# A change to a kernel

A Trainium2 kernel in raw Bass. Each change is traced through the code before it is run; then its result is given, and at the end why.

## The inputs

From the reference program:

~~~python
D_MODEL = 1024
BATCH = 1
SEQ = 256
DEPTH = 1
GRID_W = 64
CTX_LEN = 256
ATT_HEADS = 16
ATT_KV_HEADS = 4
ATT_HEAD_DIM = 64
ATT_GROUP = ATT_HEADS // ATT_KV_HEADS
WINDOW = 128
ATT_BLOCK = 128
ROPE_BASE = 10000.0
ATT_SCALE = ATT_HEAD_DIM ** -0.5
ML_HEADS = 4
ML_QK_DIM = 128
ML_V_DIM = 256
ML_CHUNK = 128
D_FF = 2816
CONV_W = 3
EPS = 1e-6
NEG_INF = -1e30
ATT_Q_W = ATT_HEADS * ATT_HEAD_DIM
ATT_KV_W = ATT_KV_HEADS * ATT_HEAD_DIM
ML_QK_W = ML_HEADS * ML_QK_DIM
ML_V_W = ML_HEADS * ML_V_DIM
ML_GATE_W = 2 * 2 * ML_HEADS
IN_SPLITS = (ATT_Q_W, ATT_KV_W, ATT_KV_W, ML_QK_W, ML_QK_W, ML_V_W, ML_V_W, ML_GATE_W, D_MODEL, D_MODEL)
IN_W = ATT_Q_W + 2 * ATT_KV_W + 2 * ML_QK_W + 2 * ML_V_W + ML_GATE_W + 2 * D_MODEL
DEPTH_2 = 2
HEAD_DIM = 64
H_FOX = 8
H_SB = 8
N_HEADS = H_FOX + H_SB
MIX_WIDTH = N_HEADS * HEAD_DIM
ATTN_IN = 3 * MIX_WIDTH + H_FOX
CONV_WIDTH = D_MODEL
CONV_K = 3
FFN_CONV_K = 3
Q_BLOCK = 128
N_ATTN = (DEPTH_2 + 1) // 2
def setup_inputs(seed=0):
    out = dict(first_inputs(seed))
    for name, value in second_inputs(seed + 1).items():
        if name != "x":
            out[name + "_2"] = value
    return out
def setup_inputs(seed=0):
    import zlib
    import numpy as np
    out = dict(_drawn_inputs(seed))
    spreads = {}
    factors = {'norm1_w': 8.0,
     'q_norm_w': 8.0,
     'k_norm_w': 8.0,
     'attn_sink': 8.0,
     'ml_norm_w': 25.28,
     'norm2_w': 7.335,
     'conv_b': 7.72,
     'attn_norm_2': 2.929,
     'fox_q_gain_2': 23.746,
     'fox_k_gain_2': 8.0,
     'sb_q_gain_2': 39.201,
     'sb_k_gain_2': 35.077,
     'conv_norm_2': 8.0,
     'ffn_norm_2': 8.0}
    for name, (base, spread) in spreads.items():
        noise = np.random.default_rng([zlib.crc32(name.encode()), seed]).standard_normal(out[name].shape)
        drawn = base * np.exp(spread * noise) if base else spread * noise
        out[name] = jnp.asarray(drawn.astype(out[name].dtype))
    for name, factor in factors.items():
        out[name] = (out[name] * factor).astype(out[name].dtype)
    return out
~~~

## The kernel

This version passes the check below. Parts that the changes do not touch are left out, as marked.

~~~python
import concourse.bass as bass
from concourse import mybir
from contextlib import ExitStack
import numpy as np
P = 128
D = 1024
KC = D // P
T = 256
HD = 64
FF = 2816
NF = FF // P
RING = 6
NEG = -1e30
EPS = 1e-6
W_IN_JOBS = (["mk"] * 4 + ["mq"] * 4 + ["mv"] * 4 + ["ak"] * 2 + ["mv"] * 4 + ["av"] * 2 + ["aq"] * 8 + ["mo"] * 8
             + ["ga"] * 8 + ["gm"] * 8)
S_BRANCH = len(W_IN_JOBS)
S_FFN1 = S_BRANCH + 3 * KC
S_ATT2 = S_FFN1 + 3 * NF
S_OUT2 = S_ATT2 + 24
S_FFN2 = S_OUT2 + KC
S_CONV = S_FFN2 + 3 * NF
S_FFN3 = S_CONV + 4 * KC
S_END = S_FFN3 + 3 * NF
MOD_FIRST = 2 * KC
# ... lines 26 to 46 left out
STREAM += [("w", s) for s in range(S_BRANCH, S_END)]
RAW_OF_W = {s: r for r, (kind, s) in enumerate(STREAM) if kind == "w"}
RAW_OF_MOD = {n: r for r, (kind, n) in enumerate(STREAM) if kind == "mod"}
# ... lines 50 to 56 stand in the diff
    late = n - held_of(first) + 1
    if i <= late:
        return first + (0 if i == 0 else (ups + 1) * i - 1) + j
    return first + (ups + 1) * late - 1 + ups + ups * (i - late - 1) + j
# ... lines 61 to 64 left out
FFN_LOOPS = (NF - held_of(S_FFN1) - 2) // 2
# ... lines 66 to 81 left out
PC = {}
# ... lines 83 to 86 left out
    PC[_name] = (_at, _at + _w)
    _at += _w
N_PARAMS = _at
# ... lines 90 to 92 left out
A_END = A_WORK + 3584
# ... lines 94 to 96 left out
def build(nc, xc_d, ccol_d, params_d, const_d, const1_d, const2_d, wgate_d, wf_d, stream_d, out_d):
# ... lines 98 to 100 left out
    with ctx:
# ... lines 102 to 106 left out
        whi = sb("whi", [P, RING, 1024], f32r)
        wlo = sb("wlo", [P, RING, 1024], f32r)
        X = sb("X", [P, KC, 2 * T])
        H = sb("H", [P, 4 * KC * T], f32r)
        Hh, Hl = (H[:, 2 * KC * T * i:2 * KC * T * (i + 1)].rearrange("p (k n) -> p k n", k=KC) for i in range(2))
        F = H[:, 0:2 * KC * T].rearrange("p (k h n) -> p k h n", k=KC, h=2)
        Fh, Fl = F[:, :, 0, :], F[:, :, 1, :]
# ... lines 114 to 116 left out
        AR = sb("arena", [P, A_END])
        K0 = sb("k0", [P, C_KEEP])
        KX = sb("kx", [P, C1_N])
        PR = sb("params", [P, N_PARAMS])
        MOD = sb("mod", [P, KC, 2, 2])
        MODB = sb("modb", [P, 4 * KC])
        SC = sb("sc", [P, 2 * KC])
        SM = sb("sm", [P, 352])
# ... lines 125 to 127 left out
        PS = ctx.enter_context(nc.psum_tensor("ps", [P, 8, 512], f32))
# ... lines 129 to 131 left out
        def pr(name, a=0, b=None, rows=slice(None)):
            lo, hi = PC[name]
            return PR[rows, lo + a:(hi if b is None else lo + b)]
        def ar(at, n, rows=slice(None)):
            return AR[rows, at:at + n]
# ... lines 137 to 150 left out
        n_v, n_y, n_t, n_r = (work[:, 512 * i:512 * i + 512] for i in range(4))
        h32 = work[:, 2048:3072].rearrange("p (s t) -> p s t", s=4)
# ... lines 153 to 167 left out
        sc2 = SM[:, 264:272]
        cwb = SM[:, 272:288].rearrange("p (s n) -> p s n", s=2)
# ... lines 170 to 174 left out
        b_scale = SM[:, 344:352]
# ... lines 176 to 189 left out
        blk_done = sem("blk_done")
        mod_used = sem("mod_used")
        mod_sum = sem("mod_sum")
        s_out = sem("out_written")
        def wait_raw(eng, r):
            eng.wait_ge(raw_in[r % RING], 16 * (r // RING + 1))
# ... lines 196 to 208 stand in the diff
            "tr_done", "av_done", "recip_bc", "t_ps", "gates2_ps", "fin_bc", "z_done", "r_done", "sbv_done", "fs_done",
            "ft_done", "fv_done", "sums_out")}
        block = ctx.enter_context(nc.Block())
        LOOPS = {f: FFN_LOOPS for f in FFN_STARTS}
        @block.sync
        def _(sp):
            def load(r, m=None):
# ... lines 216 to 225 left out
                src = stream_d[r] if m is None else stream_d[bass.ds(r + RING * m, 1)].rearrange("a p n -> p (a n)")
# ... lines 227 to 250 left out
        HU = [0, 16, 24, 32, 40, 48]
        @block.gpsimd
        def _(pool):
# ... lines 254 to 259 left out
            def rest(s, m=None):
                pool.wait_ge(hi_done, s + 1 if m is None else s + 1 + RING * m)
                slot, rslot = s % RING, RAW_OF_W[s] % RING
# ... lines 263 to 268 left out
            def x_unit(k):
                pool.tensor_tensor(sq[:, k, :], X[:, k, :], n_r, ALU.mult).then_inc(S["x_unit_pool"], 1)
# ... lines 271 to 308 left out
        for q, kind in enumerate(W_IN_JOBS):
# ... lines 310 to 315 left out
            else:
                bank = q if kind == "mk" else 0 if kind in ("mo", "gm") else len(_own) % 2
# ... lines 318 to 341 left out
            return u // 4, u % 2, (u // 2) % 2
        STEPS = 16
        SCORE_BANKS = [(1, 2), (3, 7)]
# ... lines 345 to 356 stand in the diff
        LAT_AT = [0, 256, 384, 512]
        def p_lat(h):
            return work[:, 768 * (h % 2):768 * (h % 2) + 768]
        def p_ctx(h):
            return work[:, 1536 + 1024 * (h % 2):2560 + 1024 * (h % 2)].rearrange("p (d n) -> p d n", d=2)
        a_P = [work[:, 512 * i:512 * i + 512] for i in range(3)] + [ar(A_QT, 512)]
        a_PT = [x.rearrange("p (h k q n) -> p h k q n", h=2, k=4, q=2) for x in (ar(A_MO, 2048), work[:, 1536:3584])]
        a_R = ar(A_QT + 512, T)
# ... lines 365 to 392 left out
        foxnm, foxsum, foxinv = SM[:, 292:308], SM[:, 308:324], SM[:, 324:340]
        FOX_Q = (slice(0, P), slice(P, P + T))
        def out_rows(n):
            if n >= 6:
                return [x[:, n - 5, :] for x in (Gh, Gl)]
            return [x[:, (n + 4) % KC, :] for x in (Gh, Gl)] if n < 4 else [x[:, n - 4, :] for x in (Fh, Fl)]
        tri = KX[:, C2_TRI:C2_TRI + 128]
        strict = KX[:, C2_MS:C2_MS + 384]
        spread2 = [Gl[0:40, k, :] for k in (0, 3)]
        head_rows = [Gh[0:40, 4, :], Gh[0:40, 5, :], Gl[0:40, 1, :], Gl[0:40, 2, :]]
        def fin_out(i):
# ... lines 404 to 414 stand in the diff
            def mm3(out, lh, ll, rh, rl, start, stop):
                pe.matmul(out, lh, rh, start=start, stop=False, skip_group_check=True)
                pe.matmul(out, lh, rl, start=False, stop=False, skip_group_check=True)
                return pe.matmul(out, ll, rh, start=False, stop=stop, skip_group_check=True)
            def w(s, k):
                return whi[:, s % RING, k * P:(k + 1) * P], wlo[:, s % RING, k * P:(k + 1) * P]
            def product_t(s, out, c0, n, norm=None, att=False):
                for k in range(KC):
                    if att:
# ... lines 424 to 430 stand in the diff
                    if norm is not None and norm >= LATE and k == KC - 3:
                        sumsq(norm, 0, KC - 2)
                if norm is not None and norm >= LATE:
                    sumsq(norm, KC - 2, KC)
            def product_halves(s, bank, norm=None):
                for k in range(KC):
                    if norm is not None:
                        pe.wait_ge(S["hl_done"], HU[norm] + k + 1)
                    wh_, wl_ = w(s, k)
                    pe.matmul(PS[:, bank, :], wh_, F[:, k, :, :].rearrange("p h n -> p (h n)"),
                              start=k == 0, stop=False, skip_group_check=True)
                    mm = pe.matmul(PS[:, bank, T:2 * T], wl_, Fh[:, k, :], start=False, stop=k == KC - 1,
                                   skip_group_check=True)
# ... lines 444 to 449 left out
            def product_n(s, width, k0, at, hi=Hh, lo=Hl):
                for c in range(D // width):
                    k = k0 + c
                    wide = min(width, 512)
                    for half in range(width // wide):
                        cols = slice(width * c + wide * half, width * c + wide * half + wide)
                        wh_, wl_ = whi[:, s % RING, cols], wlo[:, s % RING, cols]
                        for tt, (out, first) in at(half):
                            tok = slice(tt * P, tt * P + P)
                            pe.matmul(out, hi[:, k, tok], wh_, start=k == 0 and first, stop=False,
                                      skip_group_check=True)
                            pe.matmul(out, lo[:, k, tok], wh_, start=False, stop=False, skip_group_check=True)
                            mm = pe.matmul(out, hi[:, k, tok], wl_, start=False, stop=k == KC - 1,
                                           skip_group_check=True)
# ... lines 464 to 479 left out
            def sumsq(n, lo=0, hi=KC):
                for k in range(lo, hi):
                    pe.wait_ge(S["sq_ready"], 8 * n + k + 1)
                    mm = pe.matmul(ss_out(n), ones, sq[:, k, 0:T], start=k == 0, stop=k == KC - 1,
                                   skip_group_check=True)
                    if k == KC - 1:
                        mm.then_inc(S["ss_ready"], 1)
# ... lines 487 to 738 left out
            def att_recips(b):
                pe.wait_ge(S["recip"], b + 1)
                for qt in range(2):
                    for half in range(2):
                        u = 4 * b + 2 * qt + half
                        mm = pe.matmul(PS[HD * half:HD * half + HD, 6, T + P * qt:T + P * qt + P],
                                       rinv[:, u:u + 1].broadcast_to((P, HD)), ident, start=True, stop=True,
                                       skip_group_check=True)
# ... lines 747 to 788 left out
            def ffn(f, norm):
                nf = FFN_STARTS.index(f)
                base = DOWN[f]
                def step(i, m=None):
                    def v(n, per):
                        return n if m is None else n + per * m
                    for j in range(2):
                        s = up_block(f, 2, NF, i, j)
                        if (i, j) == (1, 1) and m is None:
                            pe.wait_ge(S["newton"], norm + 1)
                        pe.wait_ge(rest_done[0], v(REST_COUNT[s], 4))
                        if i >= 2 and j == (1 if f == S_FFN1 else 0):
                            pe.wait_ge(S["down_lo"], v(base + i - 1, 2))
                        elif i >= 2:
                            pe.wait_ge(S["conv"], v(4 * NF * nf + 4 * (i - 2) + 2 * j + 2, 8))
# ... lines 804 to 810 stand in the diff
                            pe.wait_ge(rest_done[1], v(REST_COUNT[s], 2))
                        else:
                            wait_rest(pe, s)
                        pe.wait_ge(S["down_lo"], v(base + i, 2))
# ... lines 815 to 817 left out
                with pe.Fori(0, LOOPS[f]) as m:
                    step(2, m)
                    step(3, m)
# ... lines 821 to 833 stand in the diff
                g, b = i // 4, i % 4
                pe.wait_ge(S["qk_sq"], 10 + i + 1)
                pe.wait_ge(S["evac_v"], v_before + 4)
# ... lines 837 to 887 left out
            def sb_later(h):
                pe.wait_ge(S["sb_sp"], 2 * h + 2)
                pe.wait_ge(S["sb_spm"], h + 1)
                bank = 2 + h % 2
                pe.matmul(PS[:, bank, 0:T], tri, sbS[h % 2][:, 0:T], start=True, stop=False, skip_group_check=True)
                pe.matmul(PS[:, bank, P:T], ones, sbS[h % 2][:, T:T + P], start=False, stop=True,
                          skip_group_check=True)
# ... lines 895 to 1036 left out
        def _(act):
# ... lines 1038 to 1054 left out
            act.wait_ge(S["c_clear"], 1)
            act.activation(c_cols[:, :, 0:2], c_raw.rearrange("p (k v) -> p k v", v=2), ACT.Silu)\
               .then_inc(S["silu_c"], 1)
            act.wait_ge(S["small"], 1)
            def squares(n):
                width = 2 * T if n == 0 else T
                for k in range(KC):
                    if n == 0:
                        if k % 2 == 0:
                            act.wait_ge(s_x[k // 2], 16)
                    else:
# ... lines 1066 to 1084 stand in the diff
            act.wait_ge(S["wg_clear"], 1)
            for d in range(2):
                for g in range(2):
                    at = 64 * g + 32 * d
                    act.activation(wg_raw.rearrange("p (k n) -> p k n", k=KC)[:, :, at:at + 4],
                                   wg_cols.rearrange("p (k n) -> p k n", k=KC)[:, :, 8 * d + 4 * g:8 * d + 4 * g + 4],
                                   ACT.Copy).then_inc(S["wg_put"], 1)
            act.wait_ge(S["wg_put"], 4)
            act.activation(wgh[:, :, :].rearrange("p k n -> p (k n)"), wg_raw, ACT.Copy).then_inc(S["wg_hi"], 1)
            rsqrt_start(0)
# ... lines 1095 to 1099 left out
            for k in range(KC):
                act.wait_ge(S["mod_ready"], k + 1)
                act.wait_ge(*((S["x_unit"], 1) if k == 0 else (S["x_unit_pool"], k)))
                for v in range(2):
                    u = 2 * k + v
                    act.activation(Hh[:, k, v * T:v * T + T], sq[:, k, v * T:v * T + T], ACT.Identity,
                                   bias=MOD[:, k, 0, v:v + 1], scale=SC[:, u:u + 1]).then_inc(S["hh_done"], 1)
# ... lines 1107 to 1110 left out
            def evac(q, split=True, upto=None):
                kind, bank = W_IN_JOBS[q], gp_bank[q]
# ... lines 1113 to 1171 left out
            for h in range(5):
                if h < 4:
# ... lines 1174 to 1178 left out
                    for d in range(2):
                        for c in range(2):
                            r = 32 * d + h
                            act.activation(p_ctx(h)[:, d, T * c:T * c + T], PS[:, 1, T * d:T * d + T], ACT.Exp,
                                           bias=uT[:, 2 + c, r:r + 1]).then_inc(S["ctx_exp"], 1)
# ... lines 1184 to 1230 left out
            for i in range(KC):
                act.wait_ge(S["att_out"], i + 1)
                act.activation(Hh[:, i, 0:T], attT[:, i, :], ACT.Copy).then_inc(S["t_hi"], 1)
            act.preload_act_table_set("sigmoid_and_others")
            act.activation(ar(A_V + 2048, 2048), ar(A_V + 2048, 2048), ACT.Sigmoid).then_inc(S["sig_done"], 1)
            for i in range(KC):
                act.wait_ge(S["mix_y"], 3 * i + 3)
                if 2 <= i < KC - 1:
                    act.wait_ge(blk_done, down_block(S_BRANCH, 2, KC, i - 2) + 1)
                act.activation(held_pair(S_BRANCH, KC, i)[0], PS[:, 4 + 2 * (i % 2), 0:T], ACT.Copy)\
                   .then_inc(S["down_hi"], 1)
                splits_upto(up_block(S_BRANCH, 2, KC, i, 1) + RING)
            splits_upto(S_FFN1 + 3)
# ... lines 1244 to 1261 stand in the diff
                splits_upto(f + 5)
                def step(i, m=None):
                    def v(n, per):
                        return n if m is None else n + per * m
                    def splits(s):
                        if m is None:
# ... lines 1268 to 1270 left out
                    slot = i % 2
                    for j in range(2):
                        tc = TC[slot][j]
                        act.wait_ge(blk_done, v(up_block(f, 2, NF, i, j) + 1, RING))
                        if i >= 2:
                            act.wait_ge(S["down_lo"], v(base + i - 1, 2))
# ... lines 1277 to 1290 stand in the diff
                    act.activation(gated, TC[slot][gate], ACT.Silu).then_inc(S["silu_done"], 1)
                    act.wait_ge(S["h_ff"], v(NF * nf + i + 1, 2))
                    if 2 <= i < NF - 2:
                        act.wait_ge(blk_done, v(down_block(f, 2, NF, i - 2) + 1, RING))
                    act.activation(held_pair(f, NF, i)[0], gated, ACT.Copy).then_inc(S["down_hi"], 1)
# ... lines 1296 to 1301 left out
                    step(3, m)
                nxt[0] += RING * LOOPS[f]
                for i in range(2 + 2 * LOOPS[f], NF):
# ... lines 1305 to 1311 stand in the diff
            act.preload_act_table_set("natural_log_exp_and_others")
            for k in range(KC):
                act.wait_ge(S["x_ready"], 8 + k + 1)
                act.activation(Vh[:, k, :], X[:, k, 0:T], ACT.Copy, scale=pr("anorm", k, k + 1)).then_inc(S["vh_done"], 1)
                act.activation(sq[:, k, 0:T], X[:, k, 0:T], ACT.Square).then_inc(S["sq_ready"], 1)
# ... lines 1317 to 1323 stand in the diff
            def row_rsqrt(g):
                act.wait_ge(S["st_done"], 10 + 4 * g + 4)
                y = PS[0:8, g % 2, T:2 * T]
                act.activation(y, PS[0:8, g % 2, 0:T], ACT.Ln, bias=epsc[0:8], scale=1.0 / HD)\
                   .then_inc(S["row_act"], 1)
                act.wait_ge(S["row_act"], 4 + 2 * g + 1)
                act.activation(y, y, ACT.Exp, scale=-0.5).then_inc(S["row_act"], 1)
            def heads_hi(g):
                act.wait_ge(S["rq_done"], 3 + g)
                act.activation(head_rows[g][0:8, :], PS[0:8, g % 2, T:2 * T], ACT.Copy).then_inc(S["heads_hi"], 1)
# ... lines 1334 to 1434 left out
        def _(dve):
            chain = [0]
            def link(ins):
                chain[0] += 1
                ins.then_inc(S["v_chain"], 1)
                dve.wait_ge(S["v_chain"], chain[0])
# ... lines 1441 to 1456 left out
            def newton(v, y, t, r, ss, scale, ready, wait_y):
                wait_y(1)
                link(dve.tensor_scalar(v, ss, scale, EPS, ALU.mult, ALU.add))
                wait_y(2)
                link(dve.scalar_tensor_tensor(t, v, -0.5, y, ALU.mult, ALU.mult))
                link(dve.tensor_tensor(t, t, y, ALU.mult))
                dve.scalar_tensor_tensor(r, t, 1.5, y, ALU.add, ALU.mult).then_inc(ready, 1)
            mods = [MOD_FIRST]
            def late_mods(upto):
                for n in range(mods[0], upto):
                    r, at = RAW_OF_MOD[n], n - MOD_FIRST
# ... lines 1468 to 1471 left out
            def first_norm():
                for k in range(0, KC, 2):
                    dve.wait_ge(S["sq_ready"], k + 2)
                    dve.tensor_tensor(sq[:, k, :], sq[:, k, :], sq[:, k + 1, :], ALU.add).then_inc(S["sq_sum"], 1)
# ... lines 1476 to 1487 left out
                dve.scalar_tensor_tensor(n_r, ss, 1.5, n_y, ALU.add, ALU.mult).then_inc(S["newton"], 1)
                dve.wait_ge(S["newton"], 1)
                dve.tensor_tensor(sq[:, 0, :], X[:, 0, :], n_r, ALU.mult).then_inc(S["x_unit"], 1)
                mod_finish(0)
                mod_copy(1)
                for k in range(KC):
# ... lines 1494 to 1504 left out
                    for v in range(2):
                        u = 2 * k + v
                        dve.wait_ge(S["hh_done"], u + 1)
                        dve.wait_ge(S["h32_done"], u + 1)
                        dve.tensor_tensor(Hl[:, k, v * T:v * T + T], PS[:, 5, T * v:T * v + T],
                                          Hh[:, k, v * T:v * T + T].bitcast(f32), ALU.subtract)\
                           .then_inc(S["hl_done"], 1)
                    if k + 1 < KC:
                        mod_finish(k + 1)
# ... lines 1514 to 1540 stand in the diff
            dve.wait_ge(S["gates_ps"], 1)
            dve.wait_ge(S["hl_done"], 16)
            dve.tensor_scalar(gt[0:GATE_P], PS[0:GATE_P, 4, :], pr("gateb", rows=slice(0, GATE_P)), None, ALU.add)\
               .then_inc(S["gate_add"], 1)
            link(dve.memset(on, 1.0))
            link(dve.memset(bb, 0.0))
            link(dve.memset(gg, 0.0))
            dve.wait_ge(S["gate_act"], 3)
            dve.wait_ge(S["gate_add"], 1)
            dve.wait_ge(S["evac_a"], N_MK)
# ... lines 1551 to 1566 left out
            dve.tensor_tensor(uu[0:36], gt[0:36], b0[0:36], ALU.subtract).then_inc(S["rows_ready"], 1)
# ... lines 1568 to 1571 left out
            dve.tensor_tensor(NG[0:36, 1, :], NG[0:36, 0, :], b0[0:36, 0:T], ALU.subtract).then_inc(S["em_arg"], 1)
            gains_of_queries()
            def evac(q):
                kind, bank = W_IN_JOBS[q], gp_bank[q]
# ... lines 1576 to 1639 left out
                    dve.scalar_tensor_tensor(r, t, 1.5, y, ALU.add, ALU.mult).then_inc(S["rq_done"], 1)
# ... lines 1641 to 1648 left out
                dve.tensor_tensor(dens, sums, dens, ALU.max).then_inc(S["comb_done"], 1)
# ... lines 1650 to 1728 left out
            for st in range(STEPS + 3):
# ... lines 1730 to 1737 left out
                if 1 <= st <= STEPS:
                    b, _, qt = unit(2 * st - 2)
# ... lines 1740 to 1765 left out
            for i in range(KC):
# ... lines 1767 to 1769 left out
                dve.tensor_tensor(y, pa, gaT[:, i, :], ALU.mult).then_inc(S["mix_y"], 1)
                dve.tensor_tensor(pm, pm, gmT[:, i, :], ALU.mult).then_inc(S["mix_y"], 1)
                dve.wait_ge(S["mix_y"], 3 * i + 2)
                dve.tensor_tensor(pm, pm, y, ALU.add).then_inc(S["mix_y"], 1)
                dve.wait_ge(S["down_hi"], i + 1)
                hi, lo = held_pair(S_BRANCH, KC, i)
                dve.tensor_tensor(lo, pm, hi.bitcast(f32), ALU.subtract).then_inc(S["down_lo"], 1)
            dve.scalar_tensor_tensor(sc2, MODB[:, 16:24], 1.0, pr("norm2"), ALU.add, ALU.mult)\
               .then_inc(S["small"], 1)
            def wait_sums(n, last, k):
                if k < KC - 2:
                    dve.wait_ge(S["sums_out"], 3 * (n - 1) + k // 2 + 1)
                else:
                    dve.wait_ge(blk_done, last + 1)
            def add_to_x(n, last, gate=None):
                for k in range(KC):
                    wait_sums(n, last, k)
                    acc = PS[:, k // 2, (k % 2) * T:(k % 2) * T + T]
                    done = S["fin"] if n == 6 else S["x_ready"]
                    if gate is None:
                        dve.tensor_tensor(X[:, k, 0:T], acc, X[:, k, 0:T], ALU.add).then_inc(done, 1)
# ... lines 1791 to 1820 stand in the diff
                gate = 1 if f == S_FFN1 else 0
                copies = NF * nf
                def rest(s, m=None):
                    dve.wait_ge(hi_done, s + 1 if m is None else s + 1 + RING * m)
                    dve.tensor_tensor(wlo[:, s % RING, :], raw[:, RAW_OF_W[s] % RING, :],
                                      whi[:, s % RING, :].bitcast(f32), ALU.subtract).then_inc(rest_done[1], 1)
                def step(i, m=None):
                    def v(n, per):
                        return n if m is None else n + per * m
                    slot = i % 2
                    if 1 <= i <= NF - held_of(f) and BY_VECTOR[down_block(f, 2, NF, i - 1)]:
# ... lines 1832 to 1853 stand in the diff
                            dve.wait_ge(S["cw_copy"], v(copies + i + 1, 2))
# ... lines 1855 to 1861 stand in the diff
                    h = PS[:, 4 + 2 * slot + gate, 0:T]
                    dve.tensor_tensor(h, h, TC[slot][1 - gate], ALU.mult).then_inc(S["h_ff"], 1)
                    dve.wait_ge(S["down_hi"], v(base + i + 1, 2))
                    hi, lo = held_pair(f, NF, i)
# ... lines 1866 to 1874 stand in the diff
                    step(2, m)
# ... lines 1876 to 1884 stand in the diff
                    wait_sums(2, S_ATT2 - 1, k)
                    dve.scalar_tensor_tensor(X[:, k, 0:T], PS[:, k // 2, (k % 2) * T:(k % 2) * T + T],
                                             MODB[:, 24 + k:25 + k], X[:, k, 0:T], ALU.mult, ALU.add)\
                       .then_inc(S["x_ready"], 1)
                if k >= 1:
                    dve.wait_ge(S["x_ready"], 8 + k)
                    dve.wait_ge(S["vh_done"], k)
                    dve.scalar_tensor_tensor(Vl[:, k - 1, :], X[:, k - 1, 0:T], pr("anorm", k - 1, k),
                                             Vh[:, k - 1, :].bitcast(f32), ALU.mult, ALU.subtract)\
                       .then_inc(S["vl_done"], 1)
# ... lines 1895 to 1928 left out
            def forget_part(n):
# ... lines 1930 to 1938 left out
                    dve.tensor_scalar(fr[4][0:8, :], fr[3][0:8, :], -1.0, None, ALU.mult).then_inc(S["cf_ready"], 1)
                else:
                    rows_r, src = ((cfk, fr[4]), (cfq, fr[3]))[n - 3]
# ... lines 1942 to 1950 left out
                dve.scalar_tensor_tensor(sp, z, 0.0, L, ALU.max, ALU.add).then_inc(S["sb_sp"], 1)
                if h >= 2:
                    dve.wait_ge(S["sb_arg"], h - 1)
                dve.scalar_tensor_tensor(lb, z, 0.0, L, ALU.min, ALU.subtract).then_inc(S["sb_sp"], 1)
# ... lines 1955 to 1957 left out
                dve.tensor_tensor(sp, sp, strict, ALU.mult).then_inc(S["sb_spm"], 1)
# ... lines 1959 to 1991 left out
            dve.tensor_copy(rcol, PS[:, 0, 0:2]).then_inc(S["rc_done"], 1)
# ... lines 1993 to 2016 left out
                    dve.tensor_copy(q2[:, j, :], PS[:, q_bank(j), 0:T]).then_inc(S["evac_v"], 1)
# ... lines 2018 to 2080 left out
                dve.tensor_tensor(lo, b_, hi.bitcast(f32), ALU.subtract).then_inc(S["down_lo"], 1)
# ... lines 2082 to 2096 left out
    at = {up_block(first, m, n, i, j) - first: u[i] for i in range(n) for j, u in enumerate(ups)}
# ... lines 2098 to 2104 left out
    at = np.cumsum([0, 1024, 256, 256, 512, 512, 1024, 1024, 16, 1024, 1024])
# ... lines 2106 to 2149 left out
        lo, hi = PC[name]
# ... lines 2151 to 2159 left out
    for name, src in (("qn", "q_norm_w"), ("kn", "k_norm_w"), ("foxq", "fox_q_gain_2"), ("foxk", "fox_k_gain_2"),
                      ("sbq", "sb_q_gain_2"), ("sbk", "sb_k_gain_2")):
# ... lines 2162 to 2175 left out
    put("cw0", taps(inp["conv_w"][0], 1, (0, 2), inp["conv_b"][0]))
# ... lines 2177 to 2225 left out
~~~

## The check

Each version is built for the chip and then run in the instruction-level simulator with its race detector on. The run must end, and the outputs must be finite and agree with the reference within bounds. A version can fail by a data race, a semaphore race, a deadlock, NaN or inf, wrong values, a read of memory that it has not written, or a refusal by the build. The simulator fills memory that was never written with NaN and refuses most reads of bytes that still belong to an earlier tile.

## Change 1, to the kernel above

~~~diff
--- before.py
+++ after.py
@@ -50,7 +50,7 @@
 def mods_upto(s):
     return MOD_FIRST + sum(MODS_BEHIND_CHUNK) + sum(MODS_BEHIND[:s + 1])
 FFN_STARTS = (S_FFN1, S_FFN2, S_FFN3)
-LATE_STARTS = {S_FFN2 + 2: 3, S_CONV + 2: 4, S_FFN3 + 2: 5}
+LATE_STARTS = {S_FFN1 + 2: 1, S_FFN2 + 2: 3, S_CONV + 2: 4, S_FFN3 + 2: 5}
 def held_of(first):
     return 3 if first == S_BRANCH else 4
 def up_block(first, ups, n, i, j):
@@ -196,13 +196,13 @@
         def wait_rest(eng, s):
             eng.wait_ge(rest_done[BY_VECTOR[s]], REST_COUNT[s])
         S = {n: sem(n) for n in (
-            "silu_c", "half_out", "vh_done", "vl_done", "rc_ps", "rc_done", "c_clear", "blank", "wg_clear", "wg_put", "sq_ready", "sq_sum", "y0_done", "hh_done", "wg_hi", "evac_a", "gate_act", "em_done", "qk_sq",
+            "silu_c", "half_out", "bias1", "shift_hi", "vh_done", "vl_done", "rc_ps", "rc_done", "c_clear", "blank", "wg_clear", "wg_put", "sq_ready", "sq_sum", "y0_done", "hh_done", "wg_hi", "evac_a", "gate_act", "em_done", "qk_sq",
             "row_act", "ctx_exp", "lat_exp", "ml_sq", "ml_act", "att_exp", "sink_act", "recip_out", "sig_done", "t_hi",
             "down_hi", "centre", "silu_done", "f_act", "sb_l", "sb_w", "fox_exp", "t2_hi", "cu_c", "mix_t",
-            "x_ready", "half_sum", "x_unit", "x_unit_pool", "b_scale", "newton", "h32_done", "hl_done", "small", "mod_ready", "evac_v", "gate_add", "gate_lf",
-            "rows_ready", "em_arg", "ut_ready", "row_v", "rq_done", "arg_done", "pmul_done", "comb_done",
+            "x_ready", "half_sum", "x_unit", "x_unit_pool", "b_scale", "newton", "h32_done", "hl_done", "small", "mod_ready", "evac_v", "gate_add",
+            "rows_ready", "em_arg", "ut_ready", "rq_done", "arg_done", "pmul_done", "comb_done",
             "ml_norm", "qk_fin", "mask_ready", "att_max", "pt_done", "sink_sum", "recip", "att_out", "ml_m32", "t_lo",
-            "mix_y", "down_lo", "scaled", "conv", "h_ff", "cw_copy", "f_add", "f_lf", "cf_ready", "sb_sp", "sb_spm",
+            "mix_y", "down_lo", "scaled", "conv", "h_ff", "cw_copy", "f_add", "cf_ready", "sb_sp", "sb_spm",
             "sb_arg", "sb_wm", "fox_max", "fox_pt", "fox_even", "t2_lo", "mix_cu", "fin", "wg_lo",
             "spread_ready", "decay_clear", "decay_hi", "decay_split", "heads_clear", "heads_ready", "heads_hi", "heads_split", "v_chain", "v_ones", "rot_fin", "rows_read", "c_across", "modb_done",
             "c_bc", "mod_t", "mod_copy", "ss_ready", "gates_ps", "u_t", "st_done", "bc_done", "qk_done", "pv_done", "rot_done", "rstd_bc", "sc_done",
@@ -345,12 +345,17 @@
         GM_AT = {0: 0, 3: 1, 5: 2, 7: 3, 9: 4, 11: 5, 15: 6, 16: 7}
         def held_pair(first, n, i):
             if first == S_BRANCH and i == n - 1:
-                return Hh[:, 0, T:2 * T], Hl[:, 0, T:2 * T]
+                return Hl[:, 2, T:2 * T], Hl[:, 3, T:2 * T]
             if first == S_BRANCH or i < n - 2:
                 return dh[:, i % 2, :], dl[:, i % 2, :]
             return Gh[:, KC - n + i, :], Gl[:, KC - n + i, :]
+        EXT = T + 2
+        Uh, Ul = (H[:, KC * EXT * i:KC * EXT * (i + 1)].rearrange("p (k n) -> p k n", k=KC) for i in range(2))
+        taps1 = ar(2048, 240).rearrange("p (i n) -> p i n", n=10)
+        cwb1 = SM[:, 32:52].rearrange("p (s n) -> p s n", s=2)
+        bias1 = SM[:, 52:56].rearrange("p (s n) -> p s n", s=2)
         def halved(f, i):
-            return f == S_FFN1 or i > 0
+            return f != S_FFN1 and i > 0
         DOWN = {S_BRANCH: 0, S_FFN1: KC, S_FFN2: KC + NF, S_CONV: KC + 2 * NF, S_FFN3: 2 * KC + 2 * NF}
         LAT = [(0, 0, 0, 256, KX[:, C1_MF:C1_MF + 256]), (0, 1, 128, 128, KX[:, C1_MF:C1_MF + 128]),
                (1, 0, 0, 128, KX[:, C1_MB + 128:C1_MB + 256]), (1, 1, 0, 256, KX[:, C1_MB:C1_MB + 256])]
@@ -404,11 +409,13 @@
             return PS[:, 4 + i % 2, T:2 * T] if i < 8 else PS[:, 0 if i < 12 else i % 2, 0:T]
         def fin_before(i):
             return i - 1 if i < 13 else i - 2
-        LATE = 3
+        LATE = 1
         def ss_out(n):
             if n == 0:
                 return PS[:, 1, :]
-            return PS[:, 4, 0:T] if n == 1 else PS[:, 0, 0:T] if n == 2 else PS[:, 7, T:2 * T]
+            return PS[:, 0, 0:T] if n == 2 else PS[:, 7, T:2 * T]
+        def taps_of(f):
+            return cwb1 if f == S_FFN1 else cwb
         FFP = {S_FFN1: ("cw0", 0), S_FFN2: ("cw1", 1), S_FFN3: ("cw2", 2)}
         @block.tensor
         def _(pe):
@@ -424,7 +431,7 @@
                         pe.wait_ge(S["t_lo"], KC + k + 1)
                     if norm is not None:
                         pe.wait_ge(S["hl_done"], HU[norm] + (2 * k + 2 if norm == 0 else k + 1))
-                    hi, lo = (Hh, Hl) if s < S_FFN1 else (Fh, Fl)
+                    hi, lo = (Hh, Hl) if s < S_FFN1 else (Uh, Ul) if s < S_ATT2 else (Fh, Fl)
                     mm = mm3(out, *w(s, k), hi[:, k, c0:c0 + n], lo[:, k, c0:c0 + n], k == 0, k == KC - 1)
                     if k == KC - 1:
                         mm.then_inc(blk_done, 1)
@@ -804,7 +811,8 @@
                         if halved(f, i):
                             product_halves(s, 4 + 2 * (i % 2) + j, norm if (i, j) == (0, 0) else None)
                         else:
-                            product_t(s, PS[:, 4 + 2 * (i % 2) + j, 0:T], 0, T, norm if j == 0 else None)
+                            n = EXT if f == S_FFN1 else T
+                            product_t(s, PS[:, 4 + 2 * (i % 2) + j, 0:n], 0, n, norm if (i, j) == (0, 0) else None)
                     if 1 <= i <= NF - held_of(f):
                         s = down_block(f, 2, NF, i - 1)
                         if BY_VECTOR[s]:
@@ -821,13 +829,6 @@
                 for i in range(2 + 2 * LOOPS[f], NF):
                     step(i)
                 last_downs(f, 2, NF)
-            def keep_running(s, n):
-                wait_rest(pe, s)
-                for _ in range(n):
-                    pe.matmul(PS[:, 7, T:2 * T], whi[:, s % RING, 0:P], whi[:, s % RING, 0:T], start=True, stop=True,
-                              skip_group_check=True)
-            sumsq(1)
-            keep_running(S_FFN1, 32)
             ffn(S_FFN1, 1)
             v_before = gp_after[-1]["v"]
             def head_sums(i):
@@ -1066,19 +1067,11 @@
                         act.wait_ge(S["x_ready"], 8 * (n - 1) + k + 1)
                     act.activation(sq[:, k, 0:width], X[:, k, 0:width], ACT.Square).then_inc(S["sq_ready"], 1)
             def rsqrt_start(n):
-                y = n_y if n == 0 else n_y[:, 0:T] if n == 1 else PS[:, 1, 0:T] if n == 2 else PS[:, 0, 0:T]
+                y = n_y if n == 0 else PS[:, 1, 0:T] if n == 2 else PS[:, 0, 0:T]
                 act.wait_ge(S["ss_ready"], n + 1)
                 act.activation(y, ss_out(n), ACT.Ln, bias=epsc, scale=1.0 / D).then_inc(S["y0_done"], 1)
                 act.wait_ge(S["y0_done"], 2 * n + 1)
                 act.activation(y, y, ACT.Exp, scale=-0.5).then_inc(S["y0_done"], 1)
-            def norm_hi(n, u, shift=None):
-                act.wait_ge(S["h32_done"], HU[n] + u + 1)
-                k, v = divmod(u, 2) if n == 0 else (u, 0)
-                out = Fh[:, k, :]
-                if shift is None:
-                    act.activation(out, h32[:, u % 4, :], ACT.Copy).then_inc(S["hh_done"], 1)
-                else:
-                    act.activation(out, h32[:, u % 4, :], ACT.Identity, bias=shift).then_inc(S["hh_done"], 1)
             act.preload_act_table_set("natural_log_exp_and_others")
             squares(0)
             act.wait_ge(s_wg, 16)
@@ -1244,18 +1237,13 @@
             def norm_late(n, scale):
                 for k in range(KC):
                     act.wait_ge(S["x_ready"], 8 * (n - 1) + k + 1)
-                    act.activation(Fh[:, k, :], X[:, k, 0:T], ACT.Copy, scale=scale(k)).then_inc(S["hh_done"], 1)
+                    out = Uh[:, k, 1:T + 1] if n == 1 else Fh[:, k, :]
+                    act.activation(out, X[:, k, 0:T], ACT.Copy, scale=scale(k)).then_inc(S["hh_done"], 1)
                     act.activation(sq[:, k, 0:T], X[:, k, 0:T], ACT.Square).then_inc(S["sq_ready"], 1)
                 if n != 4:
                     splits_upto(nxt[0])
                 act.preload_act_table_set("natural_log_exp_and_others")
                 rsqrt_start(n)
-            def norm(n, shift=None):
-                act.preload_act_table_set("natural_log_exp_and_others")
-                squares(n)
-                rsqrt_start(n)
-                for u in range(KC):
-                    norm_hi(n, u, None if shift is None else shift(u))
             def ffn(f):
                 nf, base = FFN_STARTS.index(f), DOWN[f]
                 act.preload_act_table_set("silu_and_others")
@@ -1277,14 +1265,14 @@
                         if halved(f, i):
                             act.activation(tc, PS[:, 4 + 2 * slot + j, T:2 * T], ACT.Copy).then_inc(S["half_out"], 1)
                         splits(up_block(f, 2, NF, i, j))
+                        act.wait_ge(S["scaled"], v(2 * NF * nf + 2 * i + j + 1, 4))
                         if f == S_FFN1:
-                            act.wait_ge(S["half_sum"], v(2 * i + j + 1, 4))
-                        else:
-                            act.wait_ge(S["scaled"], v(2 * NF * (nf - 1) + 2 * i + j + 1, 4))
+                            act.wait_ge(S["bias1"], v(2 * i + j + 1, 4))
                         act.wait_ge(S["cw_copy"], v(NF * nf + i + 1, 2))
-                        bias = cwb[:, slot, 6 + j:7 + j] if f == S_FFN1 else 0.0
-                        act.activation(tc, PS[:, 4 + 2 * slot + j, 0:T], ACT.Identity, bias=bias,
-                                       scale=cwb[:, slot, 3 * j:3 * j + 1]).then_inc(S["centre"], 1)
+                        bias = bias1[:, slot, j:j + 1] if f == S_FFN1 else 0.0
+                        at = 1 if f == S_FFN1 else 0
+                        act.activation(tc, PS[:, 4 + 2 * slot + j, at:at + T], ACT.Identity, bias=bias,
+                                       scale=taps_of(f)[:, slot, 3 * j:3 * j + 1]).then_inc(S["centre"], 1)
                     gate = 1 if f == S_FFN1 else 0
                     act.wait_ge(S["conv"], v(4 * NF * nf + 4 * i + 2 * gate + 2, 8))
                     gated = PS[:, 4 + 2 * slot + gate, 0:T]
@@ -1305,7 +1293,11 @@
                     step(i)
                 splits_upto(f + 3 * NF + 3)
             act.wait_ge(S["modb_done"], 1)
-            norm(1, lambda u: MODB[:, 8 + u:9 + u])
+            act.wait_ge(S["small"], 2)
+            act.wait_ge(S["x_ready"], 1)
+            act.activation(Uh[:, :, 0:EXT:EXT - 1], MODB[:, 8:16].unsqueeze(2).broadcast_to((P, KC, 2)), ACT.Copy,
+                           scale=-1.0).then_inc(S["shift_hi"], 1)
+            norm_late(1, lambda k: sc2[:, k:k + 1])
             ffn(S_FFN1)
             act.wait_ge(s_wf, 16)
             act.activation(wfh[:, :, :].rearrange("p k n -> p (k n)"), wf_raw, ACT.Copy).then_inc(S["wg_hi"], 1)
@@ -1317,7 +1309,7 @@
             splits_upto(S_ATT2 + RING)
             rsqrt_start(2)
             for u in range(KC):
-                act.wait_ge(S["h32_done"], HU[2] + u + 1)
+                act.wait_ge(S["h32_done"], 16 + u + 1)
                 act.activation(Fh[:, u, :], PS[:, 1 + u % 3, 0:T], ACT.Copy).then_inc(S["hh_done"], 1)
                 if u % 2 == 1:
                     splits_upto(S_ATT2 + RING + u // 2)
@@ -1514,27 +1506,6 @@
                     if k == 3:
                         dve.wait_ge(S["c_across"], 1)
                     late_mods(MOD_FIRST + MODS_AFTER_CHUNK[k])
-            def norm(n, scale, shift=None):
-                dve.wait_ge(S["ss_ready"], n + 1)
-                newton(n_v[:, 0:T], n_y[:, 0:T], n_t[:, 0:T], n_r[:, 0:T], ss_out(n),
-                       1.0 / D, S["newton"], lambda x: dve.wait_ge(S["y0_done"], 2 * n + x))
-                dve.wait_ge(S["newton"], n + 1)
-                for u in range(KC + 1):
-                    if u < KC:
-                        if u >= 4:
-                            dve.wait_ge(S["hl_done"], HU[n] + u - 3)
-                        dve.scalar_tensor_tensor(h32[:, u % 4, :], X[:, u, 0:T], scale(u), n_r[:, 0:T],
-                                                 ALU.mult, ALU.mult).then_inc(S["h32_done"], 1)
-                    if u >= 1:
-                        w_ = u - 1
-                        dve.wait_ge(S["hh_done"], HU[n] + w_ + 1)
-                        hi = Fh[:, w_, :].bitcast(f32)
-                        if shift is None:
-                            dve.tensor_tensor(Fl[:, w_, :], h32[:, w_ % 4, :], hi, ALU.subtract)\
-                               .then_inc(S["hl_done"], 1)
-                        else:
-                            dve.scalar_tensor_tensor(Fl[:, w_, :], h32[:, w_ % 4, :], shift(w_), hi,
-                                                     ALU.add, ALU.subtract).then_inc(S["hl_done"], 1)
             first_norm()
             dve.wait_ge(s_par2, 16)
             dve.wait_ge(s_k0b, 16)
@@ -1791,30 +1762,39 @@
                     else:
                         dve.scalar_tensor_tensor(X[:, k, 0:T], acc, gate(k), X[:, k, 0:T], ALU.mult, ALU.add)\
                            .then_inc(done, 1)
-            def add_and_norm_late(n, last, scale):
+            def add_and_norm_late(n, last, scale, gate=None):
                 if n != 4:
                     for i in range(2):
-                        copy_taps(S_FFN2 if n == 3 else S_FFN3, i)
+                        copy_taps({1: S_FFN1, 3: S_FFN2, 5: S_FFN3}[n], i)
                 for k in range(KC + 1):
                     if k < KC:
                         wait_sums(n, last, k)
                         acc = PS[:, k // 2, (k % 2) * T:(k % 2) * T + T]
-                        dve.tensor_tensor(X[:, k, 0:T], acc, X[:, k, 0:T], ALU.add).then_inc(S["x_ready"], 1)
+                        if gate is None:
+                            dve.tensor_tensor(X[:, k, 0:T], acc, X[:, k, 0:T], ALU.add).then_inc(S["x_ready"], 1)
+                        else:
+                            dve.scalar_tensor_tensor(X[:, k, 0:T], acc, gate(k), X[:, k, 0:T], ALU.mult, ALU.add)\
+                               .then_inc(S["x_ready"], 1)
+                    if n == 1 and k == 1:
+                        dve.wait_ge(S["shift_hi"], 1)
+                        link(dve.scalar_tensor_tensor(Ul[:, :, 0:EXT:EXT - 1],
+                                                      MODB[:, 8:16].unsqueeze(2).broadcast_to((P, KC, 2)), -1.0,
+                                                      Uh[:, :, 0:EXT:EXT - 1].bitcast(f32), ALU.mult, ALU.subtract))
                     if k >= 1:
                         w_ = k - 1
+                        hi, lo = [(u[:, w_, 1:T + 1] if n == 1 else f[:, w_, :]) for u, f in ((Uh, Fh), (Ul, Fl))]
                         dve.wait_ge(S["x_ready"], 8 * (n - 1) + w_ + 1)
                         dve.wait_ge(S["hh_done"], HU[n] + w_ + 1)
-                        dve.scalar_tensor_tensor(Fl[:, w_, :], X[:, w_, 0:T], scale(w_),
-                                                 Fh[:, w_, :].bitcast(f32), ALU.mult, ALU.subtract)\
-                           .then_inc(S["hl_done"], 1)
+                        dve.scalar_tensor_tensor(lo, X[:, w_, 0:T], scale(w_), hi.bitcast(f32),
+                                                 ALU.mult, ALU.subtract).then_inc(S["hl_done"], 1)
                 dve.wait_ge(S["ss_ready"], n + 1)
                 newton(n_t[:, T:2 * T], PS[:, 0, 0:T], n_t[:, 0:T], n_r[:, 0:T], ss_out(n),
                        1.0 / D, S["newton"], lambda x: dve.wait_ge(S["y0_done"], 2 * n + x))
                 dve.wait_ge(S["newton"], n + 1)
             def copy_taps(f, i, m=None):
-                lo = PC[FFP[f][0]][0] + 8 * i
-                src = PR[:, lo:lo + 8] if m is None else PR[:, bass.ds(lo + 16 * m, 8)]
-                dve.tensor_copy(cwb[:, i % 2, :], src).then_inc(S["cw_copy"], 1)
+                lo, n, table = (2048 + 10 * i, 10, AR) if f == S_FFN1 else (PC[FFP[f][0]][0] + 8 * i, 8, PR)
+                src = table[:, lo:lo + n] if m is None else table[:, bass.ds(lo + 2 * n * m, n)]
+                dve.tensor_copy(taps_of(f)[:, i % 2, :], src).then_inc(S["cw_copy"], 1)
             def ffn(f):
                 nf = FFN_STARTS.index(f)
                 base = DOWN[f]
@@ -1832,22 +1812,26 @@
                         rest(down_block(f, 2, NF, i - 1), m)
                     for j in range(2):
                         u, tc = PS[:, 4 + 2 * slot + j, :], TC[slot][j]
-                        both = m is None and i == 0 and f != S_FFN1
+                        both = m is None and i == 0
                         for jj in ((0, 1) if both and j == 0 else () if both else (j,)):
-                            uu_ = PS[:, 4 + 2 * slot + jj, 0:T]
+                            bank = PS[:, 4 + 2 * slot + jj, :]
+                            uu_ = bank[:, 1:T + 1] if f == S_FFN1 else bank[:, 0:T]
                             if halved(f, i):
-                                nth = v(2 * (NF - 1) * nf + 2 * i + jj + 1, 4)
+                                nth = v(2 * (NF - 1) * (nf - 1) + 2 * i + jj - 1, 4)
                                 dve.wait_ge(S["half_out"], nth)
                                 dve.tensor_tensor(uu_, uu_, TC[slot][jj], ALU.add).then_inc(S["half_sum"], 1)
-                                if f != S_FFN1:
-                                    dve.wait_ge(S["half_sum"], nth)
+                                dve.wait_ge(S["half_sum"], nth)
                             else:
-                                dve.wait_ge(blk_done, up_block(f, 2, NF, i, jj) + 1)
-                            if f != S_FFN1:
-                                dve.tensor_tensor(uu_, uu_, n_r[:, 0:T], ALU.mult).then_inc(S["scaled"], 1)
+                                dve.wait_ge(blk_done, v(up_block(f, 2, NF, i, jj) + 1, RING))
+                            if f == S_FFN1:
+                                dve.wait_ge(S["cw_copy"], v(copies + i + 1, 2))
+                                dve.tensor_scalar(bias1[:, slot, jj:jj + 1], bank[:, 0:1],
+                                                  cwb1[:, slot, 8 + jj:9 + jj], cwb1[:, slot, 6 + jj:7 + jj],
+                                                  ALU.mult, ALU.add).then_inc(S["bias1"], 1)
+                            dve.tensor_tensor(uu_, uu_, n_r[:, 0:T], ALU.mult).then_inc(S["scaled"], 1)
                         dve.wait_ge(S["centre"], v(2 * NF * nf + 2 * i + j + 1, 4))
                         if f == S_FFN1:
-                            parts = ((1, T, 0), (0, T - 1, 1))
+                            parts = ((0, T, 0), (0, T, 2))
                         else:
                             parts = ((1, T, 0), (2, T, 0))
                         for n, (lo, hi, src) in enumerate(parts):
@@ -1855,7 +1839,7 @@
                             if n == 1:
                                 dve.wait_ge(S["conv"], v(4 * NF * nf + 4 * i + 2 * j + 1, 8))
                             dve.scalar_tensor_tensor(tc[:, lo:hi], u[:, src:src + hi - lo],
-                                                     cwb[:, slot, 3 * j + 1 + n:3 * j + 2 + n], tc[:, lo:hi],
+                                                     taps_of(f)[:, slot, 3 * j + 1 + n:3 * j + 2 + n], tc[:, lo:hi],
                                                      ALU.mult, ALU.add).then_inc(S["conv"], 1)
                     dve.wait_ge(S["conv"], v(4 * NF * nf + 4 * i + 4, 8))
                     dve.wait_ge(S["silu_done"], v(NF * nf + i + 1, 2))
@@ -1866,9 +1850,6 @@
                     dve.tensor_tensor(lo, h, hi.bitcast(f32), ALU.subtract).then_inc(S["down_lo"], 1)
                     if m is not None or i + 2 < NF:
                         copy_taps(f, i + 2, m)
-                if f == S_FFN1:
-                    copy_taps(f, 0)
-                    copy_taps(f, 1)
                 step(0)
                 step(1)
                 with dve.Fori(0, LOOPS[f]) as m:
@@ -1876,9 +1857,15 @@
                     step(3, m)
                 for i in range(2 + 2 * LOOPS[f], NF):
                     step(i)
-            add_to_x(1, S_FFN1 - 1, lambda k: MODB[:, k:k + 1])
+            taps_in = pr("cw0").rearrange("p (i n) -> p i n", n=8)
+            link(dve.tensor_copy(taps1[:, :, 0:8], taps_in))
+            for j in range(2):
+                link(dve.scalar_tensor_tensor(taps1[:, :, 8 + j:9 + j], taps_in[:, :, 3 * j:3 * j + 1], -1.0,
+                                              taps_in[:, :, 3 * j + 1:3 * j + 2], ALU.mult, ALU.subtract))
+                link(dve.tensor_tensor(taps1[:, :, 8 + j:9 + j], taps1[:, :, 8 + j:9 + j],
+                                       taps_in[:, :, 3 * j + 2:3 * j + 3], ALU.subtract))
             dve.wait_ge(S["small"], 2)
-            norm(1, lambda u: sc2[:, u:u + 1], lambda u: MODB[:, 8 + u:9 + u])
+            add_and_norm_late(1, S_FFN1 - 1, lambda k: sc2[:, k:k + 1], lambda k: MODB[:, k:k + 1])
             ffn(S_FFN1)
             for k in range(KC + 1):
                 if k < KC:
~~~

### Trace

1. The hunks, in order.
- `LATE_STARTS` gains `S_FFN1 + 2: 1`.
- Semaphores: `bias1` and `shift_hi` are added; `gate_lf`, `row_v` and `f_lf` are removed.
- `held_pair` for the branch's last block moves to `Hl[:, 2/3, T:2T]`. New views are `Uh`, `Ul` (258 columns), `taps1` (arena 2048..2287), `cwb1` (SM 32..51) and `bias1` (SM 52..55). `halved` is now false throughout FFN1.
- `LATE` goes from 3 to 1; `ss_out(1)` becomes bank 7, T:2T; `taps_of` is added.
- PE: `product_t` reads U for FFN1, with n = 258. `sumsq(1)` and `keep_running` are removed.
- ACT: `rsqrt_start(1)` writes bank 0; `norm_late(1)` and the shift columns replace `norm`; the centre reads columns 1..256; the h32 target becomes 16+u+1.
- DVE: `norm` is removed, `add_and_norm_late` takes a gate, `taps1` is built, `bias1` is computed, and scaling, tap sources and counts change.

2. Arithmetic. With b = W·shift, PE leaves W(x·sc2) in columns 1..256 and −b in columns 0 and 257. DVE scales only `bank[:, 1:T + 1]` by `n_r`. The true value is u+b, and zero outside the row. The left tap now reads `u[:, 0:T]` and the right tap `u[:, 2:258]`. With the bias added, an edge neighbour contributes tap·(−b+b) = 0, the required padding. `taps1[8+j]` is −c−l, then minus r; `bias1` is −b·(−(c+l+r)) + conv_b. Signs and edges agree with the old parts (1,T,0) and (0,T−1,1).

3. Is U overwritten or written too early? Uh is H columns 0..2063 and Ul is 2064..4127. The first U write follows `act.wait_ge(S["x_ready"], 1)`, which follows `sums_out` ≥ 1. PE may then still run the branch's last down products, whose final pair is read from H. Hl[:,2,T:2T] is 4096+1280 = 5376..5631 and Hl[:,3,T:2T] is 5888..6143, both beyond 4127. The old place, Hh[:,0,T:2T] = 256..511, would have collided. The new pair is written by ACT after `mix_y` 3·7+3, so both branch products of i = 7 are complete and no up product still needs those bytes. `dh` and `dl` have their definitions left out. FFN1's last pairs name Gh, Gl rows 6 and 7, whose definition is also left out.

4. Edge columns. `0:EXT:EXT - 1` is 0 and 257. ACT writes −shift and increments `shift_hi`; DVE waits for it, writes the low part through `link`, and only then issues the first `hl_done` increment. PE waits for hl_done 16+k+1, so all of U row k and its edges are ordered before the read. Moving size 258 with a 258-column output is under 512, within one bank. `sc2` is covered on ACT by `small` ≥ 2.

5. Norm sums. In (0,0), `sumsq(1, 0, 6)` runs at k = 5 and the rest after k = 7. It needs sq_ready 9..16, which ACT gives from x_ready 1..8. It writes bank 7, columns 256..511, while the open product is in bank 4, so no accumulation bits are shared. Block (1,1) writes bank 7 columns 0..257 and would overlap two columns of the sum. It first meets `pe.wait_ge(S["newton"], norm + 1)`, value 2, after DVE has read the sum and ACT's Ln has finished. The overlap is ordered.

6. The bank 0 temporary. y for n = 1 is bank 0, 0:T. ss_ready 2 requires all eight squares, hence all x_ready, hence DVE's reads of banks 0..3. The first down product into bank 0 waits for down_lo base+1, after newton. DVE waits y0_done 3 and 4, which match 2n+1 and 2n+2. On DVE's side, ACT's Exp in bank 0 overlaps only the read of bank 7. The Trainium skill's bank-collision rule is met.

7. Can this cycle? PE (0,0) needs the split of S_FFN1, and `splits_upto(S_FFN1 + 3)` stands before `norm_late(1)`. The blocks needed before newton are S_FFN1 and S_FFN1+1. The third, S_FFN1+2, is the one named in LATE_STARTS; its consumer is left out, but newton depends on (0,0) alone. No printed cycle.

8. FFN step 0: DVE does both banks. It waits blk_done, then cw_copy 1, writes bias1 1, scaled 1, then bias1 2, scaled 2. ACT waits scaled 2i+j+1 and bias1 2i+j+1. While DVE works on bank 5, ACT touches bank 4. Step 1: banks 6 and 7, counts 3 and 4. Loop trip m of step 2: scaled 5+4m, bias1 5+4m, cw_copy 3+2m, blk_done plus 6m; each matches two steps per trip. Last step 21: scaled 44 = 2·NF. FFN2 then starts from 2·NF·1, correct now that FFN1 increments `scaled`.

9. The half counts. FFN2, i = 1, jj = 0: 2·21·0+2+0−1 = 1, the first `half_out` ever, since FFN1 has none. FFN3, i = 1: 42+1 = 43, after 42 increments in FFN2. These agree.

10. Reuse of small buffers. `copy_taps(f, i+2)` overwrites `cwb1` after DVE has waited `centre` and `conv` for i; ACT's centre itself waited for bias1. `bias1[:, slot]` is rewritten two steps later, after centre. TC is rewritten by ACT after down_lo base+i−1. PE's bank j = 0 waits conv 4(i−2)+2; bank j = 1 waits down_lo. `link` covers each same-engine read-after-write while building `taps1`, as the Trainium skill's VectorE page demands (a DRAIN alone is not enough).

11. Shapes. `taps1` has 240/10 = 24 groups; `taps_in` has the width of "cw0" divided by 8. So the copy is legal only if cw0 is 192 wide. The widths are left out, so this stays open. Whether SM 32..55 and arena 2048..2287 are dead during FFN1, and whether `n_r`, now live through FFN1, is disturbed by a load into the arena, also depends on omitted lines. FFN2 already keeps `n_r` live through the same kind of loop.

12. `LATE = 1` also covers norm 2. If an omitted second-attention call passed norm 2 to `product_t`, `sumsq(2)` would run an extra time, disturbing bank 0 and `ss_ready`. No printed call does. `h32_done` has 16 increments from norm 0 and no more from norm 1, so 16+u+1 on ACT is right; hh_done and hl_done still gain 8 in norm 1, so HU holds for them.

13. Removed semaphores have no printed use. `bias1` as a DVE op has one PSUM input and two SBUF scalars, legal. ACT's centre starts at an odd fp32 column, element aligned, legal.

14. Forecast: every printed count, bank and address closes. The riskiest new access is the write of U under the branch's unfinished down products, closed by the move of the last held pair to `Hl[:, 2, T:2T], Hl[:, 3, T:2T]`. What remains is in omitted lines: the cw0 width, a norm-2 call, and scratch placement. A pass is the likelier result.

Verdict before the run: it passes the check (chance of passing: 69 in 100).

### Result

The version passed the check. It also gave the right result on a Trainium2 chip.

## Why change 1 passed

A near version deadlocked:

~~~text
DeadlockException: Deadlock detected!
simulate(): machine quiescent with 33 timeline(s) still parked — deadlock:
  core 0 I-1026: parked on SemWait { wait: SyncWait { sync_type: semaphore, id: 119, ant_name: Some("hi_done"), wait_mode: sem_ge_imm, wait_value: Some(150), wait_reg: None }, receive_overhead_ns: 35 }
  core 0 I-11361: parked on SemWait { wait: SyncWait { sync_type: semaphore, id: 141, ant_name: Some("hh_done"), wait_mode: sem_ge_imm, wait_value: Some(25), wait_reg: None }, receive_overhead_ns: 7 }
[cut]
~~~

From that version to this one:

~~~diff
--- before.py
+++ after.py
@@ -1310,5 +1310,5 @@
             rsqrt_start(2)
             for u in range(KC):
-                act.wait_ge(S["h32_done"], HU[2] + u + 1)
+                act.wait_ge(S["h32_done"], 16 + u + 1)
                 act.activation(Fh[:, u, :], PS[:, 1 + u % 3, 0:T], ACT.Copy).then_inc(S["hh_done"], 1)
                 if u % 2 == 1:
~~~

Removing DVE's `norm` also removes its 8 `h32_done` increments for norm 1. Norm 1 still gives 8 `hh_done` and 8 `hl_done` increments through `norm_late` and `add_and_norm_late`. So `HU[2]` = 24 stays right for those two semaphores, while `h32_done` stands at 16 when norm 2 begins. The line that keeps the count right is `act.wait_ge(S["h32_done"], 16 + u + 1)`, which asks for 17 to 24.

The near version kept `HU[2] + u + 1`, so its first wait asked for 25. Even 8 increments from norm 2 would reach only 24. ACT likely parked there; its own wait is in the cut part of the message. The message fits: `hh_done` is awaited at 25, the first value that this loop's `Fh` copy would give after 24. `hi_done` is awaited at 150, which is block 149 = `S_ATT2` + 7, whose split lies behind the same ACT loop (`splits_upto(S_ATT2 + RING + u // 2)`).

The rule comes from the code: a threshold counts the increments of its own semaphore. The message confirms the deadlock. U's overlap with the old last held pair is closed separately by `return Hl[:, 2, T:2 * T], Hl[:, 3, T:2 * T]`.

The trace in hindsight. The forecast was right. Step 12 decided it: norm 0 gives 16 `h32_done` increments, norm 1 none, while `hh_done` and `hl_done` keep theirs. Steps 3 and 5 to 9 recount correctly apart from two sentences. Step 3 is false in "The new pair is written by ACT": ACT writes only the high half, `Hl[:, 2, T:2 * T]`, and DVE writes the low half, `Hl[:, 3, T:2 * T]`, after `down_hi`; the ordering still holds. Step 7 is false in "The blocks needed before newton are S_FFN1 and S_FFN1+1": only `S_FFN1`, block (0,0), is needed, as the same step later says.

Steps 3, 7, 11 and 12 left doubts on omitted lines. The pass settles for the simulator that the cw0 copy is legal and that no norm-2 call or scratch overlap breaks this version; the chip result was right too.

To carry over. When a norm is rewritten so that it no longer increments one of several semaphores sharing an offset table such as `HU`, recount each semaphore separately and check every later wait that uses the table.
